# A change to a kernel

A Trainium2 kernel in raw Bass. Each change is traced through the code before it is run; then its result is given, and at the end why.

## The inputs

From the reference program:

~~~python
D_MODEL = 1024
BATCH = 1
SEQ = 512
DEPTH = 2
CTX_LEN = 256
GRID_W = 64
EPS = 1e-6
FOURIER_GROUPS = 4
FOURIER_GD = 64
FOURIER_W = FOURIER_GROUPS * FOURIER_GD
ATT_HEADS = 8
ATT_KV_HEADS = 2
ATT_GROUP = ATT_HEADS // ATT_KV_HEADS
HEAD_DIM = 64
ATT_W = ATT_HEADS * HEAD_DIM
ATT_KV_W = ATT_KV_HEADS * HEAD_DIM
HG_HEADS = 4
HG_DK = 64
HG_DV = 64
HG_W = HG_HEADS * HG_DK
MIX_W = FOURIER_W + ATT_W + HG_W
OFF_FOURIER = 0
OFF_Q = OFF_FOURIER + FOURIER_W
OFF_K = OFF_Q + ATT_W
OFF_V = OFF_K + ATT_KV_W
OFF_FF = OFF_V + ATT_KV_W
OFF_FB = OFF_FF + HG_W
OFF_I = OFF_FB + HG_W
OFF_HQ = OFF_I + HG_W
OFF_G = OFF_HQ + HG_W
PROJ_W = OFF_G + HG_W
D_FF = -(-8 * D_MODEL // (3 * 256)) * 256
ROPE_THETA = 10000.0
Q_BLOCK = 128
HG_CHUNK = 64
N_EVEN = (DEPTH + 1) // 2
N_ODD = DEPTH // 2
D_FF_2 = 2816
NORM_EPS = 1e-6
ATTN_HEADS = 8
ATTN_WIDTH = ATTN_HEADS * HEAD_DIM
ROT_DIM = HEAD_DIM // 4
ROPE_THETA_2 = 500000.0
MOBA_BLOCK = 256
MOBA_TOPK = 3
MOBA_Q_CHUNK = 32
def setup_inputs(seed=0):
    out = dict(first_inputs(seed))
    for name, value in second_inputs(seed + 1).items():
        if name != "x":
            out[name + "_2"] = value
    return out
def setup_inputs(seed=0):
    import zlib
    import numpy as np
    out = dict(_drawn_inputs(seed))
    spreads = {}
    factors = {'q_norm': 8.0,
     'k_norm': 8.0,
     'hg_norm': 4.688,
     'lru_gate_a_b_2': 39.458,
     'lru_gate_x_b_2': 8.0}
    for name, (base, spread) in spreads.items():
        noise = np.random.default_rng([zlib.crc32(name.encode()), seed]).standard_normal(out[name].shape)
        drawn = base * np.exp(spread * noise) if base else spread * noise
        out[name] = __import__('jax').numpy.asarray(drawn.astype(out[name].dtype))
    for name, factor in factors.items():
        out[name] = (out[name] * factor).astype(out[name].dtype)
    return out
~~~

## The kernel

This version passes the check below. Parts that the changes do not touch are left out, as marked.

~~~python
import numpy as np
import concourse.bass as bass
from concourse import mybir
F32 = mybir.dt.float32
F32R = mybir.dt.float32r
U8 = mybir.dt.uint8
ALU = mybir.AluOpType
ACT = mybir.ActivationFunctionType
AX_X = mybir.AxisListType.X
P = 128
D = 1024
NC = D // P
SEQ, CTX = 512, 256
TOK = SEQ + CTX
BANK = 512
DEPTH = 2
HD = 64
DFF = 2816
GROUPS = [8, 8, 6]
PANEL = NC * 2 * P
EPS = 1e-6
MOD = 6 * NC
SH_A, SC_A, G_A, SH_F, SC_F, G_F = (NC * j for j in range(6))
UF, UQ, UK, UV, UFF, UFB, UI, UHQ, UG, UN = 0, 2, 6, 7, 8, 10, 12, 14, 16, 18
# ... lines 25 to 30 left out
    at, n = {}, 0
# ... lines 32 to 36 left out
        at[name] = n
# ... lines 38 to 41 left out
    at, n = {}, 0
# ... lines 43 to 54 left out
FIRST, N_PANELS = panel_starts()
# ... lines 56 to 62 left out
def entered_stages():
    return {FIRST[name] for l in range(DEPTH) for name in (f"a{l}.up0", f"in{l}", f"b{l}.up0")}
def wide_starts():
    return entered_stages() | {FIRST[f"out{l}"] for l in range(DEPTH)}
def late_starts():
    return [FIRST[name] for name in LATE]
def split_steps():
    at, n, wide = {}, 1, wide_starts()
    for i in range(N_PANELS):
        at[i] = []
        while n < N_PANELS and n <= i + (3 if i >= FOUR else 1) and len(at[i]) < 2:
            if earlier_of(n) is not None and earlier_of(n) >= i:
                break
            if n == FIRST["out0"] + 1:
# ... lines 77 to 79 left out
        if i == FIRST["out0"] - 1:
# ... lines 81 to 84 left out
    first = FIRST["out0"]
    at["mo"] += [n for n in at[first] if n == first + 2]
    at[first] = [n for n in at[first] if n != first + 2]
    for first in late_starts():
        own = range(first, first + 4)
        at["late", first] = [n for i in own for n in at[i] if n not in own]
# ... lines 91 to 96 stand in the diff
BEGUN = 6
SPLITS = split_steps()
ENTERED = entered_stages() | {0} | {FIRST[name] + p for name in ("ff0.up0", "wi1", "ff1.up0") for p in range(2)}
def place(m):
    return {4: 4, 5: 7, 6: 5}.get(m, m if m < 4 else (1, 0, 3, 2)[(m - 7) % 4])
# ... lines 102 to 107 left out
class Signal:
    def __init__(self, sem, by=1):
        self.sem, self.by, self.n, self.at, self.final = sem, by, 0, {}, False
    def up(self, instruction, *keys):
        instruction.then_inc(self.sem, self.by)
        self.n += self.by
        for key in keys:
            self.at[key] = self.n
    def mark(self, *keys):
        for key in keys:
            self.at[key] = self.n
    def __getitem__(self, key):
        if self.final:
            return self.sem, self.at[key]
        return self.sem, self.at.get(key, 1)
    def now(self):
        return self.sem, max(self.n, 1)
# ... lines 125 to 130 left out
def program(nc, xT, cvec, cols, panels, ada_panels, w_four, lru_gates, mats, rope1, rope2, dft_x, dft_c, masks,
            causal, head_mask, head_rows, out):
    def semaphore(name):
        return nc.semaphore(name).__enter__()
    block_summed = Signal(semaphore("block_summed"))
    matmul_done = Signal(semaphore("matmul_done"))
    panel_high = Signal(semaphore("panel_high"))
    panel_low = Signal(semaphore("panel_low"))
    scalar_wrote = Signal(semaphore("scalar_wrote"))
    vector_wrote = Signal(semaphore("vector_wrote"))
    gpsimd_wrote = Signal(semaphore("gpsimd_wrote"))
    panel_landed = [Signal(semaphore(f"panel_landed_{s}"), 16) for s in range(2)]
    start_landed = [Signal(semaphore(f"start_landed_{s}"), 16) for s in range(8)]
    ada_landed = [Signal(semaphore(f"ada_landed_{s}"), 16) for s in range(2)]
    next_ada_landed = [Signal(semaphore(f"next_ada_landed_{s}"), 16) for s in range(2)]
    const_landed = Signal(semaphore("const_landed"), 16)
# ... lines 147 to 158 stand in the diff
        def __init__(self, at):
            self.at = at
        def take(self, name, shape, dt=F32):
            t = nc.alloc_sbuf_tensor_at(name, shape, dt, offset=self.at)
            self.at += -(-int(np.prod(shape[1:])) * (1 if dt is U8 else 4) // 32) * 32
            assert self.at <= base + 219 * 1024 - 256, (name, self.at)
            return t
    keep = Shelf(base)
    X = keep.take("X", [P, NC, TOK])
    raw = keep.take("raw", [P, 2, PANEL])
    WH = [keep.take(f"WH{s}", [P, NC, 2 * P], F32R) for s in range(2)]
    WL = [keep.take(f"WL{s}", [P, NC, 2 * P], F32R) for s in range(2)]
# ... lines 171 to 176 stand in the diff
    for s in (2, 3):
        top = Shelf(base + 219 * 1024 - 256 - (4 - s) * 2 * 4 * PANEL)
        WH.append(top.take(f"WH{s}", [P, NC, 2 * P], F32R))
        WL.append(top.take(f"WL{s}", [P, NC, 2 * P], F32R))
    eps = keep.take("eps", [P, 1])
    one = keep.take("one", [P, 1])
    spare = keep.take("spare", [P, 1])
    RC = keep.take("RC", [P, TOK // P])
    cv = keep.take("cv", [P, NC, 32])
    HM = keep.take("HM", [P, 4])
    sh = keep.take("sh", [P, NC, 32])
    shb = keep.take("shb", [P, 4])
    PS = nc.psum_tensor("PS", [P, 8, BANK], F32).__enter__()
    ONES, EYE, BO, RQ, D0, D1, R0, R1, R2, DC, DS = (M[:, j, :] for j in range(11))
    first = -(-keep.at // 256) * 256
    shelf = Shelf(first)
    ring_start = [shelf.take(f"ada_start{s}", [P, NC, 2 * P]) for s in range(6)]
    mix1 = []
    for l in range(DEPTH):
        shelf = Shelf(first if l == 0 else base + 219 * 1024 - 256 - UN * TOK * 4)
        b = {"U": shelf.take(f"U_{l}", [P, UN, TOK])}
        top = shelf.at if l == 0 else first
        shelf = Shelf(top)
        b["XH"] = shelf.take(f"XHp_{l}", [P, NC, TOK], F32R)
        b["XL"] = shelf.take(f"XLp_{l}", [P, NC, TOK], F32R)
        b["ada"] = [shelf.take(f"ada_win{s}_{l}", [P, NC, 2 * P]) for s in range(2)]
        b["AD"] = [shelf.take(f"AD{s}_win_{l}", [P, 2 * P]) for s in range(2)]
        shelf = Shelf(top)
        b["tab"] = shelf.take(f"rope_{l}", [P, 2, TOK])
        b["KK"] = [shelf.take(f"KK{kv}_{l}", [P, TOK]) for kv in range(2)]
# ... lines 207 to 211 left out
        b["QN"] = [shelf.take(f"QN{s}_{l}", [P, TOK if l < DEPTH - 1 else SEQ]) for s in range(2)]
# ... lines 213 to 221 left out
        shelf = Shelf(loop)
        b |= attend_buffers(shelf, f"a{l}", TOK)
        b["at_ada"] = [shelf.take(f"ada_at{s}_{l}", [P, NC, 2 * P]) for s in range(2)]
        shelf = Shelf(top)
        for k in ("F", "QP"):
            b[k] = [shelf.take(f"{k}{d}_{l}", [P, 2, TOK]) for d in range(2)]
# ... lines 228 to 230 left out
        b["S"] = [shelf.take(f"S{d}_{l}", [P, NT, 2, HD]) for d in range(2)]
        b["MK"] = shelf.take(f"MK_{l}", [P, 2, LEVELS, HD], U8)
        b["tot"] = [{h: shelf.take(f"tot{d}{h}_{l}", [P, 2, TOK // h]) for h in (2 << i for i in range(LEVELS))}
                    for d in range(2)]
        b["lb"] = shelf.take(f"lb_{l}", [P, 2, 2])
        b["oml"] = shelf.take(f"oml_{l}", [P, 2, 2])
        shelf = Shelf(top)
        n = TOK if l < DEPTH - 1 else SEQ
# ... lines 239 to 244 stand in the diff
        shelf = Shelf(at)
        b = {k: shelf.take(f"{k}_{name}", [P, NC, n], F32R) for k in order}
        b["GA"] = shelf.take(f"GA_{name}", [P, n])
        return b
    ffn = {"ff0": ffn_buffers("ff0", first, TOK), "ff1": ffn_buffers("ff1", first, SEQ, ("HH", "HL", "XH", "XL"))}
    shelf = Shelf(first)
# ... lines 251 to 254 left out
    for l in range(DEPTH):
        for name in (f"a{l}", f"b{l}"):
            shelf = Shelf(second)
            b = {"Y": shelf.take(f"Y_{name}", [P, NC, SEQ])}
            for k in ("HH", "XH", "XL", "HL"):
                b[k] = shelf.take(f"{k}_{name}", [P, NC, SEQ], F32R)
# ... lines 261 to 263 left out
        low, high = Shelf(second), Shelf(second + 4 * tile)
# ... lines 265 to 268 left out
        lows = Shelf(second).take(f"XLr_{l}", [P, 2 * NC, SEQ], F32R)
        highs = Shelf(second + 4 * tile).take(f"XHr_{l}", [P, NC, SEQ], F32R)
# ... lines 271 to 274 left out
        else:
# ... lines 276 to 282 left out
            b["sp"] = high.take("sp_", [P, 4])
            b["sq"] = high.take("sq_", [P, 4])
            shelf = Shelf(base + 219 * 1024 - 256 - 4 * 4 * PANEL)
# ... lines 286 to 290 left out
    def emit(te, ac, ve, gp, sp):
        emptied = {}
        def bank(b, signal, *key):
            emptied[b] = (signal, key)
        def wait_bank(b):
            if b in emptied:
                signal, key = emptied[b]
                te.wait_ge(*signal[key])
        def fence(eng, stage, *but):
            for s in (B, T, A, V, G):
                value = s[("end", stage)]
                if value[1] > 0 and s not in but:
                    eng.wait_ge(*value)
# ... lines 304 to 307 left out
        def flat(a, n):
            return PS[:, a:a + 2, :].rearrange("p b n -> p (b n)")[:, 0:n]
        def sp_panels():
# ... lines 311 to 316 stand in the diff
                if n == 0:
# ... lines 318 to 328 stand in the diff
            if earlier_of(n) is not None:
                ac.wait_ge(*B[("panel", earlier_of(n))])
            H.up(ac.activation(WH[s].rearrange("p k n -> p (k n)"), raw[:, n % 2, :], ACT.Copy), n)
# ... lines 332 to 336 left out
        def te_gemm(name, n, nk, XH, XL, ctx, ready, evac, beside=None, start=0):
            p0 = FIRST[name]
            for p in range(start, n):
                s = slot_of(p0 + p)
                te.wait_ge(*L[p0 + p])
                for j in range(2):
# ... lines 343 to 348 left out
                    for k in range(nk):
                        if m == 0:
                            ready(k)
                        for q, (w, x) in enumerate(((WH, XH), (WH, XL), (WL, XH))):
# ... lines 353 to 382 left out
        def te_product(to, s, j, k, XH, XL, cols, last, first=0):
# ... lines 384 to 387 left out
        def te_wide(name, stage, n, XH, XL, evac, before, place, beside=None):
# ... lines 389 to 429 left out
        def te_late(name, nk, XH, XL, ready, evac, before, begun=0, lead=2):
            p0 = FIRST[name]
            def products(m, h, ks):
                first = first_k(m)
# ... lines 434 to 537 left out
        def ac_stats(name, ctx, summed, into=RS, part=5, bc=6, between=()):
            n = TOK if ctx else SEQ
            if summed:
                ac.wait_ge(*T[(name, "sum", NC - 1)])
# ... lines 542 to 553 left out
        def ve_normed(name, XH, XL, ctx, gain, shift, ahead=None, after=None):
            ve.wait_ge(*A[(name, "RS")])
            def scale(c):
                if ahead:
                    ahead(c)
                if c >= 2:
                    if not shift and c % 2:
                        ve.wait_ge(*G[(name, "XL", c - 2)])
# ... lines 562 to 591 left out
        def te_normed(name, shift):
            return lambda k: te.wait_ge(*(V if shift or k % 2 == 0 else G)[(name, "XL", k)])
# ... lines 594 to 608 left out
        def te_raw(name, run, XH, XL, ctx, norm_ctx, evac):
# ... lines 610 to 621 left out
            def bias_sum():
                te.wait_ge(*A[(name, "bias parts")])
# ... lines 624 to 627 left out
            def panel(p, at, ready, done):
# ... lines 629 to 659 left out
            panel(0, 0, lambda k: te.wait_ge(*V[(name, "raw", k)]), raw_done)
            panel(1, 4, te_normed(name, True), lambda k, t: None)
        def ac_enter1(name, run, XH, norm_ctx, shift):
            ac.wait_ge(*T[(name, "bias parts")])
# ... lines 664 to 690 left out
        def gp_ada(name, into, signal, panel, back=None):
# ... lines 692 to 694 left out
        def te_ada_parts(name, panel, ring, landed, m):
            te.wait_ge(*landed[(name, panel)])
            wait_bank(4 + m % 2)
            for k in range(NC):
                g = slice(k % 4 * 32, k % 4 * 32 + 32)
                t = te.matmul(PS[g, 4 + m % 2, 0:2 * P], cv[:, k, :], ring[:, k, :], start=k < 4, stop=k >= 4,
                              skip_group_check=True)
            T.up(t, (name, "parts", panel))
        def te_ada_sum(name, panel, AD, m, by):
            te.wait_ge(*by[(name, "parts", panel)])
# ... lines 705 to 710 left out
        def ac_ada_parts(name, panel, AD, m):
            ac.wait_ge(*T[(name, "parts", panel)])
# ... lines 713 to 716 left out
        def ve_ada_parts(name, panel, AD, m):
            ve.wait_ge(*T[(name, "parts", panel)])
# ... lines 719 to 721 left out
            V.up(ve.tensor_copy(AD[m % 2][:], PS[:, 4 + m % 2, 0:2 * P]), (name, "parts", panel))
        def ve_ada_bias(name, panel, m, n=2):
            ve.wait_ge(*T[(name, "ada", panel)])
            ve_ada_add(name, panel, panel, PS[:, 6 + m % 2, 0:4], n)
        def ve_ada_add(name, panel, key, sums, n):
            l, p = panel // (MOD // 2), panel % (MOD // 2)
            scales = SC_A <= 2 * p < SC_A + NC or SC_F <= 2 * p < SC_F + NC
            bias = col("b_ada", l * MOD + p * 2, 2).unsqueeze(2).broadcast_to([P, 2, n])
            V.up(ve.scalar_tensor_tensor(mod[:, l, p * 2:p * 2 + 2, 0:n],
                                         sums.rearrange("p (a b) -> p a b", a=2)[:, :, 0:n],
                                         1.0 if scales else 0.0, bias, ALU.add, ALU.add),
                 (name, "mod", key), (name, "mods"))
# ... lines 734 to 774 left out
        def gp_start():
# ... lines 776 to 778 left out
            gp.wait_ge(*x_landed[0].now())
            for s, panel in enumerate(START):
                gp_ada("st", ring_start[s], start_landed[s], panel)
        def ac_start():
# ... lines 783 to 785 left out
            ac.wait_ge(*A["cv"])
            A.up(ac.activation(sh[:], cv[:], ACT.Copy, scale=0.0))
            ac.wait_ge(*V["consts"])
            for c in range(NC):
                if c % 2 == 0:
                    ac.wait_ge(*x_landed[c // 2].now())
# ... lines 792 to 840 left out
        def te_start():
            te.wait_ge(*V["consts"])
            te_root("wi0", True, False, 0)
            te.wait_ge(*A["cv"])
# ... lines 845 to 894 left out
        def ac_project(l):
# ... lines 896 to 900 left out
            for at, to, ctx in project_spans(l):
                name = run_of(l, at)
                def evac(m, j, name=name, at=at):
                    first = l and at == 0
# ... lines 905 to 932 left out
        def te_head_mean(name, N, sq=0, to=6):
            te.wait_ge(*A[(name, "hsq")])
            for a in range(0, N, BANK):
                wait_bank(to + a // BANK)
# ... lines 937 to 949 left out
        def te_head_spread(name, b, N):
            te.wait_ge(*V[(name[0], "inverse")])
            for a in range(0, N, BANK):
                wait_bank(6 + a // BANK)
# ... lines 954 to 982 left out
        def ac_turned(name, dst, n):
            for j in range(n):
                ac.wait_ge(*T[(name, "turn", j)])
                A.up(ac.activation(dst(j), PS[:, 4 + j % 2, 0:P], ACT.Copy), (name, "turn", j))
        def rows(h):
            return slice(h * HD, (h + 1) * HD)
        def te_attend(name, b, tiles, Q, K, Vt, kv_ready, prep, panels=None, banks=range(4), between=None):
            n = len(tiles)
            def beside(g):
                c, t = divmod(g, n)
                if prep and t < len(prep.parts) and c + 1 < 4:
                    prep.te(c + 1, t, 6 + g % 2)
            def scores(g):
                c, t = divmod(g, n)
                q0, k0, nk, dm = tiles[t]
                if t == 0:
                    te.wait_ge(*G[(name, c, "QR")])
                for k in banks:
                    wait_bank(k)
                for a in range(0, nk, BANK):
                    for h in range(2):
                        m = te.matmul(PS[:, 2 * h + a // BANK, 0:min(BANK, nk - a)], Q(c, h, q0),
                                      K(c, h, k0 + a, min(BANK, nk - a)), start=True, stop=True)
# ... lines 1006 to 1008 left out
            def turn(g, h):
                q0, k0, nk, dm = tiles[g % n]
                nkt, low = nk // P, nk // P // 2
# ... lines 1012 to 1018 stand in the diff
                    m = te.transpose(to, b["PB"][h][:, kt * P:(kt + 1) * P], EYE)
                    if kt == low - 1:
                        T.up(m, (name, "PTa", g, h))
# ... lines 1022 to 1028 stand in the diff
                for k in range(NC):
                    r = slice(k % 4 * 32, k % 4 * 32 + 32)
                    te.matmul(PS[r, to, 2 * P:4 * P], cv[:, k, :], b["at_ada"][g % 2][:, k, :], start=k < 4, stop=k >= 4,
                              skip_group_check=True)
            def panel_sum(g):
                te.wait_ge(*A[(name, "inverses", g)])
                for j in range(2):
                    t = te.matmul(PS[:, 5, 3 * P + 2 * j:3 * P + 2 * j + 2], b["RB"][g % 2][:, P + j * P:2 * P + j * P],
                                  HM[:, 2:4], start=True, stop=True)
                T.up(t, (name, "sum", g))
            def values(g):
# ... lines 1040 to 1042 left out
                if g == 0 and kv_ready:
                    te.wait_ge(*kv_ready())
                for h in range(2):
                    if nk > P:
# ... lines 1047 to 1053 stand in the diff
                        te.matmul(PS[rows(h), to, 0:P], Vt(c, h, k0 // P + kt), b["PT"][g % 2][h][:, kt * P:(kt + 1) * P],
                                  start=kt == 0, stop=kt == nk // P - 1, skip_group_check=True)
                te.wait_ge(*V[(name, "rinv", g)])
                for h in range(2):
                    m = te.matmul(PS[rows(h), to, P:2 * P], b["rinv"][g % 2][:, h:h + 1].broadcast_to([P, HD]), EYE,
                                  start=True, stop=True, skip_group_check=True)
                T.up(m, (name, "O", g))
                bank(to, V, name, "out", g)
            scores(0)
            for g in range(4 * n):
# ... lines 1064 to 1068 left out
                if between:
                    between(g, 1)
                turn(g, 1)
                if g:
# ... lines 1073 to 1083 stand in the diff
                c, t = divmod(g, n)
                if other:
                    other(c, 2 * t + s)
            def exps(g, h):
# ... lines 1088 to 1095 left out
            def turn(g, h):
                q0, k0, nk, dm = tiles[g % n]
                half = nk // P // 2 * P
                if half:
                    ac.wait_ge(*T[(name, "PTa", g, h)])
                    if g >= 2:
# ... lines 1102 to 1112 stand in the diff
            exps(0, 1)
            for g in range(4 * n):
                turn(g, 0)
                if g >= 2:
# ... lines 1117 to 1125 left out
        def ve_attend(name, b, tiles, dest, mask, scale, prep, other=None, panels=None):
            n = len(tiles)
            def beside(g, s):
# ... lines 1129 to 1131 left out
                if prep and s and t < len(prep.parts) and c + 1 < 4:
# ... lines 1133 to 1146 left out
            def turn(g, h):
                q0, k0, nk, dm = tiles[g % n]
                half = nk // P // 2 * P
                ve.wait_ge(*T[(name, "PTb", g, h)])
                if g >= 2:
                    ve.wait_ge(*T[(name, "O", g - 2)])
                V.up(ve.tensor_copy(b["PT"][g % 2][h][:, half:nk], PS[:, 5, 0:nk - half]), (name, "PTb", g, h))
            def panel_bias(g):
                ve.wait_ge(*T[(name, "sum", g)])
                ve_ada_add(name, panels + g, g, PS[:, 5, 3 * P:3 * P + 4], 2 if g < 8 else 1)
            def inverse(g):
                ve.wait_ge(*A[(name, "exp", g, 1)])
                if g >= 2:
                    ve.wait_ge(*T[(name, "O", g - 2)])
# ... lines 1161 to 1168 left out
            for g in range(4 * n):
                turn(g, 0)
                if g >= 2:
                    out(g - 2)
                if g + 1 < 4 * n:
# ... lines 1174 to 1188 stand in the diff
                self.parts = [(0, SEQ), (SEQ, TOK)] if l == 0 else [(0, SEQ)]
            def te(self, c, s, to):
                a, e = self.parts[s]
                wait_bank(to)
# ... lines 1193 to 1195 left out
            def ve(self, c, s, to):
                a, e = self.parts[s]
                ve.wait_ge(*T[(self.name, c, "turned", s)])
                if c >= 2 and s == 0:
                    ve.wait_ge(*G[(self.name, c - 2, "QR")])
                V.up(ve.tensor_tensor(self.b["QN"][c % 2][:, a:e], PS[:, to, 0:e - a], self.b["tab"][:, 1, a:e], ALU.mult),
                     (self.name, c, "sin", s), (self.name, c, "sines"))
        def score_scale(l, sign):
            def of(c, q0, h):
                at = (c * NT + q0 // P) * 2 + h
                return mix1[l]["qs"][:, sign, at:at + 1]
# ... lines 1207 to 1210 left out
        def head_sources(l):
            return [(mix1[l]["U"][:, UK, :], TOK)] + [(mix1[l]["U"][:, UQ + c, :], TOK if l == 0 else SEQ)
                                                      for c in range(4)]
        def rotated_queries(l, c):
            b, name, N = mix1[l], f"at{l}", TOK if l == 0 else SEQ
            q = b["U"][:, UQ + c, 0:N]
            if c:
                gp.wait_ge(*G.now())
            G.up(gp.tensor_tensor(SQ[0][:, 0:N], q, b["CG"][:, 0:N], ALU.mult))
            gp.wait_ge(*G.now())
# ... lines 1221 to 1233 left out
        def te_fourier(l):
# ... lines 1235 to 1245 left out
            def squares(x):
                src, n = heads[x]
                te.wait_ge(*A[(at, "square", x)])
                if x == 0:
                    for a in range(0, n, BANK):
                        wait_bank(6 + a // BANK)
# ... lines 1252 to 1423 left out
        def level_bank(u, g, hh):
            return 4 * (u % 2) + 2 * g + hh
# ... lines 1426 to 1449 left out
        def gp_hgrn(l):
# ... lines 1451 to 1454 left out
            gp.wait_ge(*V[(name, "sum of keys")])
            for u in range(UNITS):
                gp.wait_ge(*T[(name, "level", u, len(hgrn_groups(l)) - 1)])
                if u >= 2:
                    gp.wait_ge(*V[(name, "tot", level_of(u))])
                    gp.wait_ge(*G[(name, "raised", u - 2)])
# ... lines 1461 to 1464 left out
                G.up(t, (name, "raised", u))
        def te_hgrn(l):
            b, name, U, N = mix1[l], f"hg{l}", mix1[l]["U"], TOK if l == 0 else SEQ
            groups = hgrn_groups(l)
            fence(te, f"at{l}")
# ... lines 1470 to 1477 left out
            def self_products(fc):
                if fc == 0:
                    te.wait_ge(*V[(name, "kq")])
                for a in range(0, N, BANK):
                    to = self_bank(l, fc) + a // BANK
                    wait_bank(to)
                    t = te.matmul(PS[:, to, 0:min(N, a + BANK) - a], BO, b["KQ"][:, fc, a:min(N, a + BANK)],
# ... lines 1485 to 1491 stand in the diff
                    te.wait_ge(*V[(name, "QP", d)])
                    te.wait_ge(*keys_ready(l, d))
                else:
                    te.wait_ge(*G[(name, "raised", u - 2)])
                    te.wait_ge(*V[(name, "raised", u - 2)])
# ... lines 1497 to 1502 stand in the diff
                            r = slice(hh * HD, (hh + 1) * HD)
                            to = level_bank(u, g, hh)
                            queries = b["QP"][d][r, f, j * P:(j + 1) * P].rearrange("p (b t) -> p b t", t=2 * h)
                            keys = early if h == HD else slice(0, P)
                            t = te.matmul(PS[keys, to, x * HD:(x + 1) * HD],
                                          U[r, UFF + 2 * d + f, j * P + keys.start:j * P + keys.stop],
                                          queries[:, :, late], start=True, stop=True)
                    T.up(t, (name, "level", u, g))
                    for hh in range(2):
                        bank(level_bank(u, g, hh), A if h == HD else V, name, "pred", u, g, hh)
            def turn_keys(d):
                te.wait_ge(*G[(name, "raised", UNITS - 2 + d)])
# ... lines 1515 to 1522 left out
            def increments(d):
# ... lines 1524 to 1526 left out
                for i, j in enumerate(visits(d)[:-1]):
# ... lines 1528 to 1538 left out
            def into(j, f, hh):
                to = 4 + 2 * f + j // 4
                first = (to, hh) not in opened
                opened.add((to, hh))
                return PS[hh * HD:(hh + 1) * HD, to, (j % 4) * P:(j % 4 + 1) * P], first
            def outputs():
# ... lines 1545 to 1548 left out
                for j in range(N // P):
                    for f in range(2):
                        for hh in range(2):
                            to, first = into(j, f, hh)
                            t = te.matmul(to, b["hVT"][:, j, f * P + hh * HD:f * P + (hh + 1) * HD],
                                          b["att"][:, hh, 2 * j + f, :], start=first, stop=False, skip_group_check=True)
                T.up(t, (name, "outputs"))
            def state_outputs(d):
                te.wait_ge(*V[(name, "S", d)])
                te.wait_ge(*V[(name, "raised", UNITS - 2 + d)])
                for j in range(N // P):
                    i = visits(d).index(j)
                    for f in range(2):
                        for hh in range(2):
                            if i:
                                r = slice(hh * HD, (hh + 1) * HD)
                                to, first = into(j, f, hh)
                                t = te.matmul(to, b["S"][d][r, i, f, :], b["QP"][d][r, f, j * P:(j + 1) * P],
                                              start=False, stop=d == 1, skip_group_check=True)
                T.up(t, (name, "out", d))
            def dense(to, n):
# ... lines 1570 to 1583 stand in the diff
            for d in range(2):
                turn_keys(d)
                increments(d)
            outputs()
# ... lines 1588 to 1597 left out
        def ac_hgrn(l):
            b, name, U, N = mix1[l], f"hg{l}", mix1[l]["U"], TOK if l == 0 else SEQ
            fence(ac, f"at{l}")
# ... lines 1601 to 1605 left out
                A.up(ac.activation(b["F"][d][:], z, ACT.Sigmoid), (name, "sg", d))
                ac.wait_ge(*A.now())
                A.up(ac.activation(z, z, ACT.Sigmoid, scale=-1.0), (name, "sk", d))
            for g in range(3):
# ... lines 1610 to 1617 stand in the diff
            if l:
                for q in SPLITS[FIRST["wo1"]]:
                    ac_split(q)
            for u in (UNITS - 2, UNITS - 1):
                late, early = sides(*level_of(u))
                for g, (c0, c1) in enumerate(hgrn_groups(l)):
                    ac.wait_ge(*T[(name, "level", u, g)])
                    for hh in range(2):
                        ac.wait_ge(*V[(name, "pred", UNITS - 3, g, hh)])
                        A.up(ac.activation(b["att"][early, hh, 2 * c0:2 * c1, late],
                                           PS[early, level_bank(u, g, hh), 0:2 * (c1 - c0) * HD].rearrange(
                                               "p (c t) -> p c t", t=HD), ACT.Copy),
                             (name, "pred", u, g, hh), (name, "preds"))
            for d in range(2):
                for g in range(3):
                    ac.wait_ge(*T[(name, "keys", d, g)])
                    A.up(ac.activation(KT_of(b, d)[:, 2 * g:2 * g + 2, :],
                                       PS[:, key_banks(d)[g], :].rearrange("p (a n) -> p a n", a=2), ACT.Copy),
# ... lines 1636 to 1653 left out
        def ve_hgrn(l):
# ... lines 1655 to 1680 left out
            V.up(ve.tensor_tensor(b["KQ"][:, :, 0:N], U[:, UFF:UFF + 2, 0:N], U[:, UFB:UFB + 2, 0:N], ALU.add),
                 (name, "sum of keys"))
            def block_totals(h):
                for d in range(2):
                    parts = totals(l, d, h).rearrange("p f (b t) -> p f b t", t=2)
                    if h > 1:
# ... lines 1687 to 1692 stand in the diff
                if u >= 2:
                    ve.wait_ge(*V[(name, "tot", (d, h))])
                    ve.wait_ge(*V[(name, "raised", u - 2)])
# ... lines 1696 to 1701 stand in the diff
                for g, (c0, c1) in enumerate(groups):
                    n = 2 * (c1 - c0)
                    ve.wait_ge(*T[(name, "level", u, g)])
                    for hh in range(2):
# ... lines 1706 to 1709 left out
                        V.up(ve.copy_predicated(at[:, :, :, late], mask.broadcast_to([P, n, HD // h, h]),
                                                PS[:, level_bank(u, g, hh), 0:n * HD].rearrange("p (c b t) -> p c b t", c=n, t=h)),
# ... lines 1712 to 1717 left out
            def states(d):
                S = b["S"][d]
                ve.wait_ge(*T[(name, "inc", d)])
                for i, j in enumerate(visits(d)[:-1]):
                    new = PS[:, increment_banks(d)[i // 4], (i % 4) * P:(i % 4 + 1) * P].rearrange("p (f e) -> p f e", f=2)
                    if i == 0:
                        V.up(ve.tensor_copy(S[:, 1], new), (name, "S", d))
# ... lines 1725 to 1730 left out
            ve.wait_ge(*G[(name, "zeros")])
            ve.wait_ge(*table_landed[name])
            for u in range(UNITS):
# ... lines 1734 to 1738 left out
                if u == 2:
                    ve.wait_ge(*V[(name, "sum of keys")])
# ... lines 1741 to 1774 left out
        def ve_square_sum(name, key, u, n, first=False):
# ... lines 1776 to 1789 left out
        def te_out1(l):
            b, name, ctx = mix1[l], f"wo{l}", l == 0
            N = TOK if ctx else SEQ
            def products(m, k):
                s, to, cut = slot_of(FIRST[name] + m // 2), out_bank(l, m), slice(m % 2 * P, (m % 2 + 1) * P)
                if k == 0:
                    te.wait_ge(*L[FIRST[name] + m // 2])
# ... lines 1797 to 1828 left out
        def ac_out1(l):
            b, name, n = mix1[l], f"wo{l}", TOK if l == 0 else SEQ
            for fc in range(2):
                ac.wait_ge(*V[(f"hg{l}", "mixed", fc)])
# ... lines 1833 to 1989 left out
        def ac_boundary(before, producer, result, stage, high, store=None):
# ... lines 1991 to 2202 left out
                        V.up(ve.tensor_tensor(SQ[c][:, 0:SEQ], PS[:, place(2 * c + 1), :], RN[:], ALU.mult), (up, "up", c))
# ... lines 2204 to 2241 left out
        def gp_in2():
            b = mix2[0]
            gp.wait_ge(*B[("panel", FIRST["a0.down2"] + 3)])
# ... lines 2245 to 2365 left out
        def ve_beside_in(m):
            b = mix2[0]
            if 10 <= m < 18:
                i = m - 10
                ve.wait_ge(*T[("mo", "turned", i)])
                if i >= 2:
                    ve.wait_ge(*G[("mo", "rotated", i - 2)])
# ... lines 2373 to 2385 left out
                V.up(ve.tensor_scalar(b["sp"][:], b["sp"][:], 1.0, None, ALU.add), ("lru", "1+e"))
# ... lines 2387 to 2389 left out
                V.up(ve.tensor_tensor(b["sp"][:], b["sp"][:], b["sq"][:], ALU.add))
                ve.wait_ge(*V.now())
                V.up(ve.tensor_scalar(b["sp"][:], b["sp"][:], -8.0, None, ALU.mult), ("lru", "sp"))
            if 10 <= m < 14:
# ... lines 2394 to 2396 left out
                ve.wait_ge(*V[("lru", "sp")])
                V.up(ve.tensor_scalar(r, r, b["sp"][:, c:c + 1], None, ALU.mult))
# ... lines 2399 to 2420 left out
        def gp_moba():
            b = mix2[0]
            gp.wait_ge(*table_landed["mo"])
            for i in range(8):
                gp.wait_ge(*V[("in0", "u", 8 + i)])
                if i:
                    gp.wait_ge(*G.now())
                G.up(gp.tensor_tensor(SQ[0][:, 0:SEQ], b["U"][i], b["tab"][:, 0, :], ALU.mult))
                gp.wait_ge(*G.now())
# ... lines 2430 to 2504 left out
        def te_out2(l):
# ... lines 2506 to 2508 left out
            te_late(name, NC, lambda k: b["XHr"][k], lambda k: b["XLr"][k],
                    lambda k: te.wait_ge(*(G if l and k < NC - 1 else V)[(name, "XL", k)]), evac, name,
# ... lines 2511 to 2544 left out
        def sync_program():
            sp_start()
            sp_panels()
            sp.wait_ge(*out_landed["out"])
# ... lines 2549 to 2691 left out
def rotation(pairs, heads=2, source=None):
    m = np.zeros((P, P), np.float32)
    for h in range(heads):
        base = (source if source is not None else h) * HD
        for first, w in pairs:
# ... lines 2697 to 2750 left out
    return dict(mats=mats, rope1=rope1, rope2=rope2, dft_x=dft(SEQ), dft_c=dft(CTX), masks=masks, causal=causal,
                head_rows=head_rows,
                head_mask=np.concatenate([np.repeat(np.eye(2, dtype=f), HD, 0), np.tile(np.eye(32, 2, dtype=f), (4, 1))], 1))
# ... lines 2754 to 2764 left out
    both = np.concatenate([gate.reshape(D, DFF // P, P), up.reshape(D, DFF // P, P)], 2).reshape(D, 2 * DFF)
    both = column_panels(both)
    out, at = [], 0
# ... lines 2768 to 2771 left out
def lay_out(a):
# ... lines 2773 to 2784 left out
    parts = []
# ... lines 2786 to 2796 left out
    panels = np.concatenate(parts, 0)
# ... lines 2798 to 2805 left out
    return dict(xT=xT, cvec=cvec, cols=np.ascontiguousarray(cols), panels=panels, ada_panels=ada, w_four=w_four,
                lru_gates=gates, **tables())
# ... lines 2808 to 2819 left out
~~~

## The check

Each version is built for the chip and then run in the instruction-level simulator with its race detector on. The run must end, and the outputs must be finite and agree with the reference within bounds. A version can fail by a data race, a semaphore race, a deadlock, NaN or inf, wrong values, a read of memory that it has not written, or a refusal by the build. The simulator fills memory that was never written with NaN and refuses most reads of bytes that still belong to an earlier tile. The race detector takes semaphore waits and drains, with what follows from them, as order. Queue order serves between TensorE's matmuls and transposes, except in the row-tile case below; on another engine it does not order a compute instruction's write after an earlier compute instruction's read, whatever the distance. It also counts as data races, when nothing orders them, two engines on one PSUM bank and 32-partition quadrant, reads included; two matmuls from different row tiles of one tiling mode into one bank and quadrant; and two Pool instructions in which different Q7 cores both read or both write the same 16 partitions, the cores being counted from each operand's start partition. A wait on an engine's compute instruction covers its earlier compute instructions. Most reads of SBUF or PSUM bytes last written under another tensor's name are refused, padding included.

## Change 1, to the kernel above

~~~diff
--- before.py
+++ after.py
@@ -91,6 +91,8 @@
         for i in own:
             at[i] = [n for n in at[i] if n in own]
     return at
+AT_PANELS = 12
+HG_STEPS = [[2], [2, 2, 1, 2, 1, 2]]
 LATE = ["ff1.down2"] + [name for l in range(DEPTH) for name in (f"a{l}.down2", f"out{l}", f"b{l}.down2")]
 PARTS = [slice(0, SEQ // 2), slice(SEQ // 2, SEQ), slice(0, SEQ)]
 WHOLE = 2
@@ -147,12 +149,13 @@
     cvec_landed = Signal(semaphore("cvec_landed"), 16)
     x_landed = [Signal(semaphore(f"x_landed_{i}"), 16) for i in range(4)]
     table_landed = Signal(semaphore("table_landed"), 16)
+    piece_landed = [Signal(semaphore(f"piece_landed_{s}"), 16) for s in range(6)]
     heads_landed = Signal(semaphore("heads_landed"), 16)
     out_landed = Signal(semaphore("out_landed"), 16)
     B, T, H, L, A, V, G = (block_summed, matmul_done, panel_high, panel_low, scalar_wrote, vector_wrote,
                            gpsimd_wrote)
     signals = [B, T, H, L, A, V, G, const_landed, cvec_landed, table_landed, heads_landed, out_landed]
-    signals += x_landed + panel_landed + start_landed + ada_landed + next_ada_landed
+    signals += x_landed + panel_landed + start_landed + ada_landed + next_ada_landed + piece_landed
     arena = nc.sbuf_tensor("arena", [P, 219 * 256], F32).__enter__()
     base = 4352
     class Shelf:
@@ -171,6 +174,7 @@
     C = keep.take("C", [P, NCOL])
     M = keep.take("M", [P, mats.shape[1], P])
     mod = keep.take("mod", [P, DEPTH, MOD, 2])
+    stats = keep.at
     SQ = [keep.take(f"SQ{s}", [P, TOK]) for s in range(2)]
     SS = keep.take("SS", [P, TOK])
     RS = keep.take("RS", [P, TOK])
@@ -239,6 +243,14 @@
         halves_out = shelf.take(f"out_{l}", [P, 2 * NC, n], F32R)
         b["XHo"] = [halves_out[:, i, :] for i in ((0, 1, 2, 3, 8, 9, 4, 5), (0, 1, 2, 12, 13, 14, 8, 9))[l]]
         b["XLo"] = [halves_out[:, i, :] for i in ((10, 11, 12, 13, 14, 15, 6, 7), (3, 4, 5, 15, 6, 7, 10, 11))[l]]
+        piece = 4 * 4 * 2 * P
+        spare_at = base + 219 * 1024 - 256 - piece if l == 0 else base + 219 * 1024 - 256 - UN * TOK * 4 - 2 * piece
+        ad = (first if l == 0 else base + 219 * 1024 - 256 - UN * TOK * 4) + UK * TOK * 4
+        shelf = Shelf(ad)
+        b["hg_AD"] = [shelf.take(f"AD{s}_hg_{l}", [P, 2 * P]) for s in range(2)]
+        b["pieces"] = [nc.alloc_sbuf_tensor_at(f"piece{s}_{l}", [P, NC // 2, 2 * P], F32, offset=at)
+                       for s, at in enumerate([stats + i * piece for i in range(3)] + [spare_at]
+                                              + ([spare_at + piece, shelf.at] if l else []))]
         mix1.append(b)
     ring_start += mix1[0]["ada"]
     def ffn_buffers(name, at, n, order=("XH", "XL", "HH", "HL")):
@@ -311,6 +323,9 @@
             for n in range(N_PANELS):
                 if n == FIRST["wo0"] + 2:
                     sp_ada_panels()
+                    sp_hgrn_panels(0)
+                if n == FIRST["wo1"] + 2:
+                    sp_hgrn_panels(1)
                 if n >= 2:
                     sp.wait_ge(*L[n - 2])
                 panel_landed[n % 2].up(sp.dma_start(raw[:, n % 2, :], panels[n]), n)
@@ -318,11 +333,31 @@
                     sp_x()
         def sp_ada_panels():
             fence(sp, "fo0")
-            for g in range(MOD // 2):
+            for g in range(AT_PANELS):
                 if g >= 2:
                     sp.wait_ge(*T[("at0", "O", g - 2)])
                 next_ada_landed[g % 2].up(sp.dma_start(mix1[0]["at_ada"][g % 2].rearrange("p k n -> p (k n)"),
                                                   ada_panels[MOD // 2 + g]), ("at0", g))
+        def hgrn_panel(l, m):
+            return MOD // 2 + AT_PANELS + l * sum(HG_STEPS[0]) + m
+        def hgrn_steps(l):
+            n = 0
+            for u, count in enumerate(HG_STEPS[l]):
+                yield u - 1, list(range(n, n + count))
+                n += count
+        def sp_hgrn_panels(l):
+            pieces, name = mix1[l]["pieces"], f"hg{l}"
+            fence(sp, f"fo{l}")
+            sp.wait_ge(*G[(f"at{l}", 3, "QR")])
+            if l == 0:
+                sp.wait_ge(*T[("at0", "O", AT_PANELS - 1)])
+            for q in range(2 * sum(HG_STEPS[l])):
+                s, h = q % len(pieces), q % 2
+                if q >= len(pieces):
+                    sp.wait_ge(*T[(name, "half", q - len(pieces))])
+                piece_landed[s].up(sp.dma_start(pieces[s].rearrange("p k n -> p (k n)"),
+                                                ada_panels[hgrn_panel(l, q // 2)][:, h * PANEL // 2:(h + 1) * PANEL // 2]),
+                                   (name, q))
         def ac_split(n):
             s = slot_of(n)
             ac.wait_ge(*panel_landed[n % 2][n])
@@ -1012,7 +1047,7 @@
                 te.wait_ge(*A[(name, "exp", g, h)])
                 wait_bank(4)
                 wait_bank(5)
-                if panels and h and g >= 2:
+                if panels and h and 2 <= g < AT_PANELS + 2:
                     panel_sum(g - 2)
                 for kt in range(nkt):
                     to = PS[:, 4, kt * P:(kt + 1) * P] if kt < low else PS[:, 5, (kt - low) * P:(kt - low + 1) * P]
@@ -1022,7 +1057,7 @@
                         bank(4, A, name, "PTa", g, h)
                 T.up(m, (name, "PTb", g, h))
                 bank(5, V, name, "PTb", g, h)
-                if panels and h and g >= 2:
+                if panels and h and 2 <= g < AT_PANELS + 2:
                     bank(5, V, name, "mod", g - 2)
             def panel_parts(g, to):
                 te.wait_ge(*next_ada_landed[g % 2][(name, g)])
@@ -1047,7 +1082,7 @@
                         te.wait_ge(*A[(name, "PTa", g, h)])
                     te.wait_ge(*V[(name, "PTb", g, h)])
                 wait_bank(to)
-                if panels:
+                if panels and g < AT_PANELS:
                     panel_parts(g, to)
                 for kt in range(nk // P):
                     for h in range(2):
@@ -1073,11 +1108,6 @@
                     values(g - 1)
                 beside(g)
             values(4 * n - 1)
-            if panels:
-                for g in (4 * n - 2, 4 * n - 1):
-                    wait_bank(5)
-                    panel_sum(g)
-                    bank(5, V, name, "mod", g)
         def ac_attend(name, b, tiles, scale, other=None, panels=None):
             n = len(tiles)
             def beside(g, s):
@@ -1102,11 +1132,11 @@
                         ac.wait_ge(*T[(name, "O", g - 2)])
                     A.up(ac.activation(b["PT"][g % 2][h][:, 0:half], PS[:, 4, 0:half], ACT.Copy), (name, "PTa", g, h))
             def inverses(g):
-                w = 3 * P if panels else P
+                w = 3 * P if panels and g < AT_PANELS else P
                 ac.wait_ge(*T[(name, "O", g)])
                 if g >= 2:
                     ac.wait_ge(*V[(name, "out", g - 2)])
-                    if panels:
+                    if panels and g < AT_PANELS + 2:
                         ac.wait_ge(*T[(name, "sum", g - 2)])
                 A.up(ac.activation(b["RB"][g % 2][:, 0:w], PS[:, 6 + g % 2, P:P + w], ACT.Copy), (name, "inverses", g))
             exps(0, 0)
@@ -1174,15 +1204,13 @@
                     maxima(g + 1, 0)
                     maxima(g + 1, 1)
                 turn(g, 1)
-                if panels and g >= 2:
+                if panels and 2 <= g < AT_PANELS + 2:
                     panel_bias(g - 2)
                 inverse(g)
                 beside(g, 0)
                 beside(g, 1)
             for g in (4 * n - 2, 4 * n - 1):
                 out(g)
-                if panels:
-                    panel_bias(g)
         class AxialQueries:
             def __init__(self, l):
                 self.l, self.b, self.name = l, mix1[l], f"at{l}"
@@ -1485,7 +1513,7 @@
                                   start=True, stop=True)
                     bank(to, V, name, "self", fc)
                 T.up(t, (name, "self", fc))
-            def level(u):
+            def level(u, sums=None):
                 d, h = level_of(u)
                 late, early = sides(d, h)
                 if u < 2:
@@ -1497,6 +1525,8 @@
                 for g, (c0, c1) in enumerate(groups):
                     for hh in range(2):
                         wait_bank(level_bank(u, g, hh))
+                    if g and sums:
+                        sums(steps[-1], level_bank(u, g, 0), BANK // 2)
                     for x in range(2 * (c1 - c0)):
                         j, f = c0 + x // 2, x % 2
                         for hh in range(2):
@@ -1570,14 +1600,44 @@
                 wait_bank(to)
                 for _ in range(n):
                     te.matmul(PS[:, to, :], BO, U[:, UQ, 0:SEQ], start=True, stop=True)
+            def panel_parts(m, to):
+                wait_bank(to)
+                for q in (2 * m, 2 * m + 1):
+                    piece = q % len(b["pieces"])
+                    te.wait_ge(*piece_landed[piece][(name, q)])
+                    for k in range(4):
+                        t = te.matmul(PS[k * 32:k * 32 + 32, to, 0:2 * P], cv[:, q % 2 * 4 + k, :],
+                                      b["pieces"][piece][:, k, :], start=q % 2 == 0, stop=q % 2 == 1,
+                                      skip_group_check=True)
+                    T.up(t, (name, "half", q))
+                bank(to, A, name, "parts", m)
+            def panel_sums(ms, to, at):
+                if not at:
+                    wait_bank(to)
+                for i, m in enumerate(ms):
+                    te.wait_ge(*A[(name, "parts", m)])
+                    for j in range(2):
+                        a = at + 4 * i + 2 * j
+                        t = te.matmul(PS[:, to, a:a + 2], b["hg_AD"][m % 2][:, j * P:(j + 1) * P], HM[:, 2:4],
+                                      start=True, stop=True)
+                    T.up(t, (name, "sum", m))
+                if not at:
+                    bank(to, V, name, "mod", ms[-1])
+            steps = dict(hgrn_steps(l))
             for g in range(3):
                 turn_values(g)
                 if g == 1:
-                    dense(5, 4)
+                    for m in steps[-1]:
+                        panel_parts(m, 4 + m)
+                    dense(3, 2)
             for u in range(UNITS):
-                level(u)
+                level(u, panel_sums if l == 0 and u == 0 else None)
+                if l and u - 1 in steps:
+                    panel_sums(steps[u - 1], 3, 0)
                 if l and u < 5:
-                    dense(7, 2)
+                    dense(7, 1)
+                    for m in steps[u]:
+                        panel_parts(m, 7)
                 if u == 5:
                     self_products(0)
                     self_products(1)
@@ -1610,8 +1670,17 @@
                 ac.wait_ge(*T[(name, "v", g)])
                 A.up(ac.activation(b["hVT"][:, 2 * g:2 * g + 2, :],
                                    PS[:, 6 + g % 2, :].rearrange("p (a n) -> p a n", a=2), ACT.Copy), (name, "v", g))
+            def panel_parts(m, to):
+                ac.wait_ge(*T[(name, "half", 2 * m + 1)])
+                if m >= 2:
+                    ac.wait_ge(*T[(name, "sum", m - 2)])
+                A.up(ac.activation(b["hg_AD"][m % 2][:], PS[:, to, 0:2 * P], ACT.Copy), (name, "parts", m))
+            for m in range(2):
+                panel_parts(m, 4 + m)
             for fc in range(2):
                 A.up(ac.activation(U[:, UG + fc, 0:N], U[:, UG + fc, 0:N], ACT.Silu), (name, "g", fc))
+            for m in range(2, sum(HG_STEPS[l])):
+                panel_parts(m, 7)
             ac.wait_ge(*T[(name, "self", 1)])
             for k in (3, 4, 5) if l else (4, 5):
                 ac_out_half(l, k)
@@ -1687,6 +1756,7 @@
                         ve.wait_ge(*V[(name, "tot", (d, h))])
                     V.up(ve.tensor_tensor(b["tot"][d][2 * h][:].unsqueeze(3), parts[:, :, :, 0:1], parts[:, :, :, 1:2],
                                           ALU.mult), (name, "tot", (d, 2 * h)))
+            steps = dict(hgrn_steps(l))
             def raised(u):
                 d, h = level_of(u)
                 ve.wait_ge(*T[(name, "level", u, len(groups) - 1)])
@@ -1696,6 +1766,11 @@
                 else:
                     ve.wait_ge(*V[(name, "QP", d)])
                 V.up(raise_queries(ve, l, u, own_features(l, 0)), (name, "raised", u))
+                for i, m in enumerate(steps.get(u - 1, [])):
+                    panel, at = hgrn_panel(l, m), 4 * i + (0 if l else BANK // 2)
+                    ve.wait_ge(*T[(name, "sum", m)])
+                    ve_ada_add(name, panel, m, PS[:, 3 if l else level_bank(0, 1, 0), at:at + 4],
+                               2 if panel < MOD // 2 + 8 else 1)
             def preds(u):
                 d, h = level_of(u)
                 late, early = sides(d, h)
~~~

### Trace

1. Diff, in order.
 - AT_PANELS=12 and HG_STEPS are new.
 - Six piece_landed semaphores are added.
 - `stats` marks the offset of SQ0.
 - hg_AD is laid over U's UK column. Pieces of 4096 B are laid over SQ/SS/RS, at spare_at, and after hg_AD for l=1.
 - SP: sp_ada_panels stops at 12, and sp_hgrn_panels(0) and (1) are added.
 - Attention TE, ACT and DVE panel work stops after 12, and both tails go.
 - te_hgrn gains panel_parts in banks 4, 5 and 7 and panel_sums in bank 2 (l=0) or 3 (l=1). dense moves from (5,4) to (3,2) and from (7,2) to (7,1).
 - ac_hgrn copies parts to hg_AD. The DVE's raised() adds the modulations.

2. Is every panel of layer 1 still made? MOD=48, so MOD//2=24. Attention makes 24..35. hgrn_panel(0,m)=36+m gives 36 and 37. hgrn_panel(1,m)=38+m with sum 2+2+1+2+1+2=10 gives 38..47. That is 24 in all. Panels 36 on are p=12..23, the feed-forward shift, scale and gate of layer 1 (SH_F=24, so p=12), wanted after hg1. The three A groups, p=0..11, stay in attention and precede layer 1. The width is 2 only for panels below 32, as before, so hgrn panels write one column.

3. Attention limits. TE panel_sum(g-2) runs for g=2..13, so sums 0..11. DVE panel_bias runs for the same g. TE panel_parts runs for g<12. ACT copies 3P columns for g<12, so no unwritten PSUM is read at g=12. ACT waits `T[(name, "sum", g - 2)]` for g<14, which covers sums 10 and 11 before RB is reused. The removed tail handled g=22 and 23, which no longer exist. `bank(5, V, name, "mod", g - 2)` names only keys 0..11, which DVE raises. No missing key arises.

4. Piece layout. A piece is 4*4*256=4096 B, matching [P,4,256] fp32. Three of them take 12288 B, exactly SQ0, SQ1, SS and RS at 3072 B each. hg_AD takes 2048 B of UK's 3072, and for l=1 piece 5 runs from ad+2048 to ad+6144, exactly the end of UV. It does not reach UFF. spare_at for l=0 is the last 4096 B of the arena; for l=1, two pieces lie just below U_1.

5. Who still holds those bytes? SQ[0] is used by rotated_queries on Pool. SP waits `fence(sp, f"fo{l}")` and `G[(f"at{l}", 3, "QR")]`, the last chunk. Head squares and means belong to the Fourier stage as far as te_fourier's `squares` shows. For l=0 the top of the arena may hold at_ada, and the wait on T ("at0","O",11) covers its last matmuls, because panel_parts(11) precedes O 11 on TE. hg_AD is written by ACT after `fence(ac, f"at{l}")`. For piece 5 of l=1, the K and V preparation precedes the late queries; the lines are left out. Lines early in ve_hgrn are also left out; no printed conflict over SQ, SS and RS is found.

6. SP by hand. For l=0 there are q=0..3 with four pieces, so no "half" wait. For l=1 there are q=0..19 with six pieces: q=6 waits half 0, q=19 waits half 13 (m=6). Half 13 is issued at u=2, whose matmuls need only q<=13. Each slot semaphore has one DMA in flight: half q-6 on TE itself follows the landing wait. This meets the DMA warning in the Trainium skill's "DMA: Bandwidth & Descriptors" about two DMAs in flight sharing one semaphore. Between layers the fo1 fence orders them. SP then resumes with panel wo1+2; ACT's split of SPLITS[wo1] stands after all its panel parts, so no cycle shows.

7. Half contents. h*PANEL//2 is column 0 or 1024, that is k=0..3 or 4..7. TE uses cv index q%2*4+k and quadrant k, start on the even half and stop on the odd. The old code put k and k+4 in the same quadrant, so the sums agree. The Trainium skill's PSUM page says first_mm clears per bank and quadrant; the four starts go to four quadrants, so none clears another's sum. All 128 partitions of 256 columns are written before ACT copies them.

8. Panels 0 and 1. TE after turn_values(1) writes banks 4 and 5 behind wait_bank. ACT does v 0, 1, 2 and then parts 0 and 1. TE's turn_values(2) needs only A v 0 for bank 6, so ACT is reached. level(1) on banks 4 and up waits A parts through `bank`.

9. Sum for l=0, in level(0) at g=1: level_bank(0,1,0)=2, columns 256..263. Does group 1 overwrite them? The l=1 dense on bank 7 shows four token tiles fit one group there, 2*4*64=512 columns; l=0 has six, so 4+2 gives 256 columns. hgrn_groups itself is left out. TE waits bank 2, then A parts; later level matmuls start afresh in columns 0..255, and starting clears bits, not data. DVE's raised(0) waits T of the last group before reading bank 2, so TE has finished there. Could level(2) write early? It waits bank 2's V pred and V raised(0). If raised(0) runs before preds(0), the pred covers the adds; the call order is left out, and the definition order and critical path favour it.

10. l=1, u by hand.
 - u=0: level in banks 0 and 1; panel_sums([0,1],3,0) waits bank 3 and A parts 0 and 1; dense(7,1); parts 2 and 3 in bank 7. Part 3 waits A parts 2, which waits sum 0, already issued.
 - u=1: sums 2 and 3 wait V mod 1, made in raised(0), which needs T level 0 and sum 1, both past. Then part 4.
 - u=2: sum 4, then parts 5 and 6. ACT's part m waits sum m-2, always in an earlier step: for m=5 sum 3 (u=1), for m=6 sum 4.
 - u=5: sums 8 and 9, then self_products, whose wait_bank on bank 3 sees V mod 9.
 
 No ring closes.

11. DVE offsets match: 4*i for l=1 and 256+4*i for l=0 against TE's at+4i+2j. Only one operand is in PSUM, and the output is fp32 SBUF. Reads of bank 3 fall between TE's V mod waits, and l=1 levels use banks 0, 1, 4 and 5.

12. dense(3,2) writes bank 3 after wait_bank(3), with no reader. panel_sums and dense use all 128 rows, against 64-row levels; these are different modes, not two row tiles of one mode.

13. Forecast: no failure follows from the printed lines. The riskiest access is DVE's read of bank 2 for l=0, closed by T level(0,last) before it and by the pred wait after it if raised comes first. The unseen SQ/SS/RS and spare-area users leave a lesser data-race or stale-tile risk. A pass is expected.

Verdict before the run: it passes the check (chance of passing: 71 in 100).

### Result

The version failed with a data race.

~~~text
PsumBankConflict: PSUM bank conflict (core 0): DVE READ(PS) and the earlier PE WRITE(PS) both use PSUM bank 3, partitions 0-31, and nothing orders them: the earlier instruction is PE instruction #7264 and engine DVE is only synchronized with PE instructions through #7262.
Prior Instruction I-9906 :  PE Matmult out=[dt.float32@PS_set+1542:[[4096, 128], [1, 2]]] in=[dt.float32@HM_71_set+2:[[4, 128], [1, 2]], dt.float32@AD1_hg_1_223_set+128:[[256, 128], [1, 128]]] start_tensor_calc=True stop_tensor_calc=True tile_size=(128, 128) tile_position=(0, 0)  update:S[matmul_done]++1
Current Instruction I-28877 : DVE TensorScalarPtr wait:S[matmul_done]>=451 out=[dt.float32@mod_57_set+152:[[192, 128], [2, 2]]] in=[dt.float32@PS_set+1536:[[4096, 128], [2, 2]], 0, dt.float32@C_55_set+76:[[270, 128], [1, 2]]] op0=AluOpType.add reverse0=False op1=AluOpType.add reverse1=False apply_transpose=False is_tensor_scalar_addr=False is_scalar_tensor_tensor=True is_tensor_tensor_scan=False negate_second_output=False  update:S[vector_wrote]++1
~~~

## Trying a fix

The message pairs PE #7264, writing bank 3 at column 6 (1542 - 1536) from AD1, with a DVE add that reads column 0 of the same bank. `mod` offset 152 is 96 + 28 * 2, so the add serves panel 38, which is m=0 of layer 1. `panel_sums([0, 1], 3, 0)` issues two matmuls per m: #7262 ends sum 0, and #7263 and #7264 form sum 1. In `raised(0)` the added wait on `(name, "sum", m)` covers only sum 0 at the first add, because the level's products precede both sums. Different columns do not separate accesses to one bank. The DVE has to wait for the last sum of the step before its first read. The same wait mends steps [2, 3], [5, 6] and [8, 9]. For layer 0 both sums already precede the last level group.

~~~diff
--- before.py
+++ after.py
@@ -1769,5 +1769,5 @@
                 for i, m in enumerate(steps.get(u - 1, [])):
                     panel, at = hgrn_panel(l, m), 4 * i + (0 if l else BANK // 2)
-                    ve.wait_ge(*T[(name, "sum", m)])
+                    ve.wait_ge(*T[(name, "sum", steps[u - 1][-1])])
                     ve_ada_add(name, panel, m, PS[:, 3 if l else level_bank(0, 1, 0), at:at + 4],
                                2 if panel < MOD // 2 + 8 else 1)
~~~

Every read of a step's sums now follows the last PE write of that step, and the next `panel_sums` waits for the last modulation before it writes bank 3. No ring arises: between the sums TE waits only for ACT copies, and those wait for sums m-2 of earlier steps. The wait adds no storage. What remains is a fault hidden behind this one, in left-out users of SQ, SS, RS, bank 3 or the piece areas. Chance of passing: 85 in 100.

The patched version passed the check.

The run confirms that ordering the first add of each step after that step's last sum removes the reported conflict and leaves no other that the check finds; the patched version was not run on a chip. The patch cures the fault by a real order. It gives up only the add for an earlier panel beside a later panel's sum, which was the conflict itself. For layer 0 the changed wait was already covered by the level wait.

## Why change 1 failed

The check and the Trainium skill's PSUM page decide by bank and 32-partition quadrant, not by column. Before the change these sums were made in attention, one panel per `panel_sum`: `bank(5, V, name, "mod", g - 2)` made TE's next `wait_bank(5)` wait for the DVE's add. The transposes that TE wrote into bank 5 right after the sum, in the same turn, were covered from the other side: the DVE's `turn(g, 1)` waits for `(name, "PTb", g, 1)` and stands before `panel_bias(g - 2)`.

The hazard is real on trn2 when the two accesses overlap in time: the skill page reports TensorE writes against VectorE reads in one bank and quadrant as `PSUM_COLLISION`, disjoint columns included, with mostly wrong data for the colliding reader.

The trace in hindsight. Step 11 went wrong: "Reads of bank 3 fall between TE's V mod waits". Those waits hold back only later uses of the bank, such as the next step's sums. `if not at: wait_bank(to)` stands once before the loop over ms, so inside one step TE goes from one sum to the next with no wait on the DVE. Step 10 treated mod 1 as the moment that matters and never asked what the read for mod 0 waits for.

Step 9 did find the wait that covers both sums at l=0, but the same question was not put to l=1, where the sums are issued after `level(u)`. Its worry about bank 2, and the SQ/SS/RS worry of step 13, were not faults the checker reported; the patched version keeps those lines. Step 13's "no failure follows from the printed lines" was false too: `panel_sums` and `raised` are both printed, and the riskiest access was the read of bank 3 at l=1, not that of bank 2 at l=0.

To carry over. When a change puts several small matmul results into one PSUM bank, check that each read is ordered against every write of the batch to that bank and quadrant: either the first read waits for the last write, or each later write waits for the reads before it. Disjoint columns do not separate the engines.
